# A change to a kernel

A Trainium2 kernel in Tile for eight cores. Each change is traced through the code before it is run; then its result is given, and at the end why.

## The inputs

From the reference program:

~~~python
D_MODEL = 2048
BATCH = 1
SEQ = 512
DEPTH = 1
GRID_W = 64
MIX_WIDTH = D_MODEL
MLA_HEADS = 8
MLA_NOPE = 128
MLA_ROPE = 64
MLA_V = 128
MLA_Q_RANK = 512
MLA_KV_RANK = 256
ROPE_THETA = 10000.0
NA_HEADS = 8
NA_HEAD_DIM = 128
NA_ROWS_MAX = 8
NA_COLS = 16
D_FF = 4 * D_MODEL
Q_BLOCK = 128
NORM_EPS = 1e-6
MLA_WIDTH = MLA_HEADS * MLA_V
NA_WIDTH = NA_HEADS * NA_HEAD_DIM
MLA_QK = MLA_NOPE + MLA_ROPE
IN_COLS = MLA_Q_RANK + MLA_KV_RANK + MLA_ROPE + 3 * NA_WIDTH
kernel_name = "hybrid_mla_natten_sqrelu_block"
_drawn_inputs = setup_float32
def setup_float32(seed: int = 0) -> dict:
    key = jax.random.key(0)
    ks = jax.random.split(key, 20)
    f32 = jnp.float32
    def nrm(k, shape, scale):
        return jax.random.normal(k, shape, f32) * scale
    def gain(k, n):
        return 1.0 + 0.02 * jax.random.normal(k, (DEPTH, n), f32)
    return {
        "x": jax.random.normal(ks[0], (BATCH, SEQ, D_MODEL), f32),
        "attn_norm_g": gain(ks[1], D_MODEL),
        "w_in": nrm(ks[2], (DEPTH, D_MODEL, IN_COLS), D_MODEL ** -0.5),
        "q_norm_g": gain(ks[3], MLA_Q_RANK),
        "w_uq": nrm(ks[4], (DEPTH, MLA_Q_RANK, MLA_HEADS * MLA_QK), MLA_Q_RANK ** -0.5),
        "kv_norm_g": gain(ks[5], MLA_KV_RANK),
        "w_ukv": nrm(ks[6], (DEPTH, MLA_KV_RANK, MLA_HEADS * (MLA_NOPE + MLA_V)), MLA_KV_RANK ** -0.5),
        "na_rpb": nrm(ks[7], (DEPTH, NA_HEADS, 2 * NA_ROWS_MAX - 1, 2 * NA_COLS - 1), 0.5),
        "mla_out_norm_g": gain(ks[8], MLA_WIDTH),
        "na_out_norm_g": gain(ks[9], NA_WIDTH),
        "w_out": nrm(ks[10], (DEPTH, MIX_WIDTH, D_MODEL), MIX_WIDTH ** -0.5),
        "mlp_norm_g": gain(ks[11], D_MODEL),
        "w_ff1": nrm(ks[12], (DEPTH, D_MODEL, D_FF), D_MODEL ** -0.5),
        "w_ff2": nrm(ks[13], (DEPTH, D_FF, D_MODEL), (1.5 * D_FF) ** -0.5),
        "final_norm_g": 1.0 + 0.02 * jax.random.normal(ks[14], (D_MODEL,), f32),
    }
def setup_float32(seed=0):
    import zlib
    import numpy as np
    out = dict(_drawn_inputs(seed))
    spreads = {}
    factors = {'q_norm_g': 5.861,
     'kv_norm_g': 3.314,
     'mla_out_norm_g': 5.713,
     'na_out_norm_g': 5.424,
     'mlp_norm_g': 4.31,
     'final_norm_g': 2.8}
    for name, (base, spread) in spreads.items():
        noise = np.random.default_rng([zlib.crc32(name.encode()), seed]).standard_normal(out[name].shape)
        drawn = base * np.exp(spread * noise) if base else spread * noise
        out[name] = __import__('jax').numpy.asarray(drawn.astype(out[name].dtype))
    for name, factor in factors.items():
        out[name] = (out[name] * factor).astype(out[name].dtype)
    return out
def setup_inputs():
    return {k: jnp.asarray(v).astype(jnp.bfloat16) for k, v in setup_float32(0).items()}
~~~

## The kernel

This version passes the check below. Parts that the changes do not touch are left out, as marked.

~~~python
import numpy as np
import ml_dtypes
import concourse.bass as bass
from concourse import mybir
BF = mybir.dt.bfloat16
F32 = mybir.dt.float32
ACT = mybir.ActivationFunctionType
ALU = mybir.AluOpType
AX = mybir.AxisListType
ALL = ("core_a", "core_b", "hbm")
EPS = 1e-6
NEG = -1e30
# ... lines 13 to 24 left out
def _constants():
    bf = ml_dtypes.bfloat16
    p = np.arange(128)
    ident = np.eye(128)
    flip = ((p[:, None] // 64 == p[None, :] // 64) & (p[:, None] % 64 + p[None, :] % 64 == 63)) * 1.0
    half = 32
    inv = 10000.0 ** (-np.arange(half, dtype=np.float64) / half)
    ang = inv[:, None] * np.arange(512)[None, :]
    cos64 = np.concatenate([np.cos(ang)] * 2, 0)
    sin64 = np.concatenate([np.sin(ang)] * 2, 0)
    cs = np.concatenate([cos64, sin64], 0)
    cos2 = np.concatenate([cos64, cos64], 0)
    sin2 = np.concatenate([sin64, sin64], 0)
    dup = np.zeros((128, 128))
    rot = np.zeros((128, 128))
    for m in range(128):
        k = m % 64
        dup[k, m] = 1.0
        if k < 32:
            rot[32 + k, m] = -1.0
        else:
            rot[k - 32, m] = 1.0
    u = p % 64
    c = 63 - u
    start = np.clip(c - 8, 0, 48)
    cp = np.arange(64)
    inw = (cp[None, :] >= start[:, None]) & (cp[None, :] < start[:, None] + 16)
    m01 = inw * 1.0
    mneg = np.where(inw, 0.0, NEG)
    sel = np.zeros((128, 64))
    for q in range(128):
# ... lines 56 to 70 stand in the diff
    out = outs[0]
    ident_np, pack_np = _constants()
# ... lines 73 to 81 stand in the diff
    from contextlib import ExitStack
    def after(dma, other):
        tc.add_manual_dep(
            dma.ins, other.ins.name, mybir.DependencyInfo(mybir.DependencyClass.Sync, mybir.DependencyReason.DATA), reason="turn"
        )
    with ExitStack() as es:
        per = es.enter_context(tc.sbuf_pool(name="per", bufs=1))
        work = es.enter_context(tc.sbuf_pool(name="work", bufs=2))
        psA = es.enter_context(tc.psum_pool(name="psA", bufs=1))
        psS = es.enter_context(tc.psum_pool(name="psS", bufs=3))
        psT = es.enter_context(tc.psum_pool(name="psT", bufs=1))
        es.enter_context(tc.manual_schedule())
        arena = es.enter_context(tc.sbuf_pool(name="arena", bufs=1))
        def at(kb, shape, dt, name):
            return arena.tile(shape, dt, name=name, tag=name, offset=kb * 1024)
# ... lines 97 to 101 left out
        def turn():
            turns[0] ^= 1
            return tpp[:, turns[0], :]
        ident = per.tile([128, 128], BF, name="ident")
        pack = per.tile([128, NPK], BF, name="pack")
        off = 0
        pk = {}
        for n, wd in PACK:
            pk[n] = pack[:, off : off + wd]
            off += wd
        warm = at(40, [128, 512], BF, "warm")
        nc.vector.memset(warm[:], 0.0)
        ones = per.tile([128, 128], BF, name="ones")
        nc.vector.memset(ones[:], 1.0)
        eps = per.tile([128, 1], F32, name="eps")
        nc.vector.memset(eps[:], EPS)
        zero = per.tile([128, 1], F32, name="zero")
        nc.vector.memset(zero[:], 0.0)
        w1 = per.tile([128, 16, 1024], BF, name="w1")
        wo = at(72, [128, 16, 256], BF, "wo")
# ... lines 122 to 128 stand in the diff
        x2r = [per.tile([128, 8, 64], BF, name=f"x2r{h}") for h in range(2)]
        xss_all = per.tile([128, 8, 4], F32, name="xss_all")
# ... lines 131 to 137 stand in the diff
        T2 = per.tile([128, 14, 64], BF, name="T2")
        T2r = per.tile([128, 468], BF, name="T2r")
# ... lines 140 to 146 stand in the diff
            nc.scalar.activation(dst, src, ACT.Ln, bias=eps[:] if bias is None else bias, scale=1.0 / n)
# ... lines 148 to 164 stand in the diff
        nc.gpsimd.memset(rp[:], 0.0)
        nc.gpsimd.dma_start(out=rp[:, 48 : 48 + 465], in_=ins["na_rpb"][0, 0].rearrange("a b -> (a b)").rearrange("(o f) -> o f", o=1))
        nc.gpsimd.dma_start(out=rpb_d[:, :], in_=rp[:])
        def load_in(dst, col, lo, hi):
            return nc.sync.dma_start(
# ... lines 170 to 212 stand in the diff
                inc = cc.remote_dma_broadcast_einops(dst[:], src, remote_sem=sem, repeat=pat)
            else:
                inc = cc.remote_dma_broadcast_einops(dst[:], src, remote_sem=sem, rearrange=rearrange)
# ... lines 216 to 230 stand in the diff
            if gate is not None:
                after(d, gate)
            if len(seq) >= depth:
# ... lines 234 to 240 stand in the diff
        for r2_ in range(2):
            base = rpb_d[:, :]
            src = bass.AP(tensor=base.tensor, offset=(1 - r2_) * 31, ap=[[1, 64], [1, 468]])
# ... lines 244 to 249 stand in the diff
        load(g_fin[:], bass.AP(tensor=ins["final_norm_g"], offset=0, ap=[[256, 8], [0, 16], [1, 256]]))
        def load_w1(b, gate=None):
            for i in range(2):
                load(
                    w1[:, 8 * i : 8 * i + 8, b * 256 : (b + 1) * 256],
                    ins["w_ff1"][0, i * 1024 : (i + 1) * 1024, b * 256 : (b + 1) * 256].rearrange("(k p) e -> p k e", p=128),
                    gate,
                )
        qT = per.tile([128, 512], BF, name="qT")
        kT = per.tile([128, 512], BF, name="kT")
        nv = per.tile([128, 4, 128], BF, name="nv")
        qacc = psA.tile([128, 512], F32, name="qacc", tag="A1")
# ... lines 262 to 316 stand in the diff
        qn = at(8, [128, 512], BF, "qn")
        qr = at(9, [128, 512], BF, "qr")
        kn = at(10, [128, 512], BF, "kn")
        mv = at(11, [128, 4, 128], BF, "mv")
        krope = at(12, [128, 512], BF, "krope")
# ... lines 322 to 363 stand in the diff
        def softmax(sps, key, scale=None):
            nm = work.tile([128, 1], F32, name="nm", bufs=4)
            nc.vector.tensor_reduce(nm[:], sps[:], AX.X, ALU.max, negate=True)
            P = work.tile([128, 512], BF, name="P", bufs=3)
            sm = work.tile([128, 1], F32, name="sm", bufs=4)
            if scale is None:
                nc.scalar.activation(P[:], sps[:], ACT.Exp, bias=nm[:], accum_out=sm[:])
            else:
                nc.vector.tensor_tensor(nm[:], nm[:], scale, ALU.mult)
                nc.scalar.activation(P[:], sps[:], ACT.Exp, bias=nm[:], scale=scale, accum_out=sm[:])
            Pt[key] = (P, sm)
        def S_m(i):
            sps = psS.tile([128, 512], F32, name="sps", tag="S")
            nc.tensor.matmul(sps[:], qn[:, i * 128 : (i + 1) * 128], kn[:], start=True, stop=False)
            nc.tensor.matmul(sps[:], qr[:, i * 128 : (i + 1) * 128], krope[:], start=False, stop=True)
            softmax(sps, ("m", i), scale=rq[:, 0, i : i + 1])
        def S_n(i):
            sps = psS.tile([128, 512], F32, name="sps", tag="S")
            nc.tensor.matmul(sps[:], pk["flip"], T2[:, 6 - 2 * i : 14 - 2 * i, :].rearrange("p a b -> p (a b)"), start=True, stop=False)
            nc.tensor.matmul(sps[:], qT[:, i * 128 : (i + 1) * 128], kT[:], start=False, stop=True)
            softmax(sps, ("n", i))
        def B(kind, i):
            P, sm = Pt[kind, i]
            rs = work.tile([128, 1], F32, name="rs")
            nc.vector.reciprocal(rs[:], sm[:])
            nc.vector.tensor_scalar(P[:], P[:], rs[:], None, ALU.mult)
        def Tr(kind, i):
            P, sm = Pt.pop((kind, i))
            PT = PTm if kind == "m" else PTn
            tp = turn()
            for k in range(4):
                nc.tensor.transpose(tp[:, k * 128 : (k + 1) * 128], P[:, k * 128 : (k + 1) * 128], ident[:])
            nc.scalar.copy(PT[:, :, i * 128 : (i + 1) * 128], tp.rearrange("p (k q) -> p k q", k=4))
        sqs = {}
        def PV(kind, h, tag):
            v, PT, g, dst = (mv, PTm, gT[:, 24:25], a_all[h]) if kind == "m" else (nv, PTn, gT[:, 25:26], n_all[h])
            ops = psA.tile([128, 256], F32, name=f"{kind}ps", tag=tag)
            for k in range(4):
                nc.tensor.matmul(ops[:], v[:, k, :], PT[:, k, h * 256 : h * 256 + 256], start=k == 0, stop=k == 3)
            oT = per.tile([128, 256], BF, name=f"{kind}T{h}")
            nc.vector.tensor_scalar(oT[:], ops[:], g, None, ALU.mult)
            sq = per.tile([128, 256], BF, name=f"{kind}sq{h}")
            nc.scalar.activation(sq[:], ops[:], ACT.Square)
            sqs[kind, h] = sq
            return bcast(dst, oT[:])
        def Row(kind, h):
            dst = (ass_all if kind == "m" else nss_all)[h]
            sps = psS.tile([128, 256], F32, name="sps", tag="S")
            nc.tensor.matmul(sps[0:1, :], ones[:, 0:1], sqs[kind, h][:], start=True, stop=True)
            row = per.tile([1, 256], BF, name=f"{kind}row{h}")
            nc.vector.tensor_copy(row[:], sps[0:1, :])
            bcast(dst, row[:], "R p f -> S (R p) f")
        def vproj(lo, hi):
            for k in range(lo, hi):
                for t in range(4):
                    nc.tensor.matmul(vacc[:, t * 128 : (t + 1) * 128], xT[:, k, t * 128 : (t + 1) * 128], wqkv[2][:, k, :], start=(k == 0 and t == 0), stop=(k == 15 and t == 3), skip_group_check=True)
        def row_rms(rows, name):
            bps = psS.tile([128, 256], F32, name="sps", tag="S")
            nc.tensor.matmul(bps[:], ones[0:8, :], rows[:], start=True, stop=True)
            r = per.tile([128, 256], F32, name=name)
            inv_rms(r[:], bps[:], 1024)
            return r
        def wide(r):
            return r[:].unsqueeze(1).broadcast_to([128, 2, 256])
        def out_a(h, tag):
            psa = psA.tile([128, 2, 256], F32, name="psa", tag=tag)
            for m in range(2):
                for k in range(8):
                    nc.tensor.matmul(psa[:, m, :], wo[:, k, m * 128 : (m + 1) * 128], a_all[h][:, k, :], start=k == 0, stop=k == 7)
            return psa
        def base_x(h, psa, rab):
            t1 = work.tile([128, 2, 256], F32, name="t1")
            nc.vector.tensor_tensor(t1[:], psa[:], wide(rab), ALU.mult)
            b_ = at(40 + 2 * h, [128, 2, 256], F32, f"bx{h}")
            nc.vector.tensor_tensor(b_[:], t1[:], xTo[:, :, h * 256 : (h + 1) * 256], ALU.add)
            g_ = at(44 + 2 * h, [128, 2, 256], F32, f"gx{h}")
            for m in range(2):
                nc.scalar.activation(g_[:, m, :], b_[:, m, :], ACT.Copy, scale=gT[:, 26 + m : 27 + m])
            return b_, g_
        def norm_n(h):
            rnb = row_rms(nss_all[h], f"rnb{h}")
            rng = at(36 + 2 * h, [128, 2, 256], F32, f"rng{h}")
            for m in range(2):
                nc.vector.tensor_scalar(rng[:, m, :], rnb[:], gT[:, 26 + m : 27 + m], None, ALU.mult)
            return rnb, rng
        def out_n(h, tags, rng):
# ... lines 450 to 452 left out
            for m in range(2):
                ps = psA.tile([128, 256], F32, name="psn", tag=tags[m])
                for k in range(8):
                    nc.tensor.matmul(ps[:], wo[:, 8 + k, m * 128 : (m + 1) * 128], n_all[h][:, k, :], start=k == 0, stop=k == 7)
                t2 = work.tile([128, 256], F32, name="t2")
                nc.vector.tensor_tensor(t2[:], ps[:], rng[:, m, :], ALU.mult)
                nc.vector.tensor_tensor(x2g[:, m, :], t2[:], gx[h][:, m, :], ALU.add)
                sent.append(bcast(x2T[h][m], x2g[:, m, :]))
                psn.append(ps)
            return psn, sent[1]
        x2qs = []
        x2bs = []
        def own_x2(h, psn, rnb):
            t1 = work.tile([128, 2, 256], F32, name="t1")
            for m in range(2):
                nc.vector.tensor_tensor(t1[:, m, :], psn[m][:], rnb[:], ALU.mult)
            x2b = per.tile([128, 8, 2, 2, 16], BF, name=f"x2b{h}")
            x2q = per.tile([128, 2, 256], BF, name=f"x2q{h}")
            r4 = lambda ap: ap.rearrange("p (t s j) -> p t s j", t=2, s=8)
            for m in range(2):
                ov = x2b[:, :, m, :, :].rearrange("p s t j -> p t s j")
                nc.vector.tensor_tensor(ov, r4(t1[:, m, :]), r4(bx[h][:, m, :]), ALU.add)
                nc.scalar.activation(r4(x2q[:, m, :]), ov, ACT.Square)
# ... lines 476 to 511 stand in the diff
        Tr("n", 0)
        vproj(11, 13)
        B("n", 1)
        S_n(3)
# ... lines 516 to 523 stand in the diff
        PV("n", 0, "A0")
        Tr("n", 3)
        psa0 = out_a(0, "A1")
        Row("n", 0)
        PV("n", 1, "A3")
        rab1 = row_rms(ass_all[1], "rab1")
        psa1 = out_a(1, "A2")
        load_w1(1)
        bx[0], gx[0] = base_x(0, psa0, rab0)
        Row("n", 1)
        rnb0, rng0 = norm_n(0)
        psn0, x2_sent0 = out_n(0, ("A0", "A3"), rng0)
        bx[1], gx[1] = base_x(1, psa1, rab1)
        rnb1, rng1 = norm_n(1)
        psn1, x2_sent1 = out_n(1, ("A1", "A2"), rng1)
# ... lines 539 to 542 left out
        for h in range(2):
            bcast(x2r[h], x2bs[h][:].rearrange("p s m t j -> p s (m t j)"), rearrange="R p S f -> S p R f")
        w2 = at(0, [128, 8, 2048], BF, "w2")
        w23 = ins["w_ff2"][0].rearrange("(k p) e -> p k e", p=128)
# ... lines 547 to 549 left out
        hT = at(32, [128, 8, 512], BF, "hT")
        recv = [at(48 + 4 * t, [128, 2048], BF, f"recv{t}") for t in range(4)]
        fin = [at(64 + 4 * t, [128, 8, 256], BF, f"fin{t}") for t in range(4)]
        ff = 2
        def bank(shape):
            nonlocal ff
            ff += 1
            return psA.tile(shape, F32, name="ffp", tag=f"A{ff % 4}")
        for h in range(2):
            for g in range(2):
                if g == 0 and h == 0:
                    pss = [psS.tile([128, 256], F32, name="ffs", tag="S") for _ in range(3)]
                    pss += [psA.tile([128, 256], F32, name="ffp", tag="A0")]
                else:
                    pss = [bank([128, 256]) for _ in range(4)]
                order = [(q, m) for m in range(2) for q in range(4)] if h == 0 and g == 0 else [(q, m) for q in range(4) for m in range(2)]
                for q, m in order:
                    mt = 4 * g + q
                    ps = pss[q]
                    for k in range(8):
                        nc.tensor.matmul(ps[:], w1[:, 2 * k + m, mt * 128 : (mt + 1) * 128], x2T[h][m][:, k, :], start=m == 0 and k == 0, stop=m == 1 and k == 7)
                    if m == 1:
                        rl = work.tile([128, 256], F32, name="rl")
                        nc.scalar.activation(rl[:], ps[:], ACT.Relu)
                        nc.vector.tensor_tensor(hT[:, mt, h * 256 : (h + 1) * 256], rl[:], rl[:], ALU.mult)
                if h == 0 and g == 0:
                    xsp = psS.tile([128, 4], F32, name="xsp", tag="S")
                    for t in range(4):
                        for m in range(2):
                            nc.tensor.matmul(xsp[:, t : t + 1], x2qs[t // 2][:, m, (t % 2) * 128 : (t % 2) * 128 + 128], ones[:, 0:1], start=m == 0, stop=m == 1)
                    xss = per.tile([128, 4], F32, name="xss")
                    nc.vector.tensor_copy(xss[:], xsp[:])
                    bcast(xss_all, xss[:])
                    c1.__exit__(None, None, None)
        r2 = per.tile([128, 4], F32, name="r2")
        nc.vector.tensor_reduce(r2[:], xss_all[:].rearrange("p r t -> p t r"), AX.X, ALU.add)
        nc.vector.tensor_scalar(r2[:], r2[:], 1.0 / 2048, EPS, ALU.mult, ALU.add)
        nc.vector.reciprocal(r2[:], r2[:])
        x2o = []
        for h in range(2):
            o_ = per.tile([128, 8, 4, 32], BF, name=f"x2o{h}")
            nc.gpsimd.memset(o_[:], 0.0)
            for par in range(2):
                nc.gpsimd.tensor_copy(
                    o_[:, par::2, :, par * 16 : par * 16 + 16],
                    x2r[h][:, par::2, :].rearrange("p r (q j) -> p r q j", j=16),
                )
            x2o.append(o_)
        c2 = tc.collective(replica_groups=G, shared_outs=[r[:] for r in recv] + [f[:] for f in fin], sems=13)
        cc = c2.__enter__()
        s2 = cc.sems
        zt_ = {}
        def residual(t):
            z = psS.tile([128, 256], F32, name="z", tag="S")
            for c in range(4):
                for kk in range(4):
                    nc.tensor.matmul(
                        z[32 * c : 32 * c + 32, (kk % 2) * 128 : (kk % 2) * 128 + 128],
                        x2o[t // 2][:, 2 * c + kk // 2, 2 * (kk % 2) + t % 2, :], ident[:], start=kk == 0, stop=False, skip_group_check=True,
                    )
            zt_[t] = z
        def arrive(t, lo, hi):
            z = zt_[t]
            for half in range(2):
                for c in range(lo, hi):
                    nc.tensor.matmul(
                        z[32 * c : 32 * c + 32, :], pk["sel"][:, 32 * half : 32 * half + 32],
                        recv[t][:, c * 512 + half * 256 : c * 512 + half * 256 + 256], start=False, stop=half == 1, skip_group_check=True,
                    )
        grpf = per.tile([128, 128], F32, name="grpf")
        nc.gpsimd.tensor_copy(grpf[:], pk["grp"])
        def squares(t):
            junk = work.tile([128, 256], BF, name="zjunk")
            zs = work.tile([128, 1], F32, name="zs")
            nc.scalar.activation(junk[:], zt_[t][:], ACT.Square, accum_out=zs[:])
            return zs
        def finish(t, zs):
            zt = psS.tile([128, 1], F32, name="zt", tag="S")
            nc.tensor.matmul(zt[:, 0:1], grpf[:], zs[:], start=True, stop=True)
            rf = work.tile([128, 1], F32, name="rf")
            inv_rms(rf[:], zt[:, 0:1], 2048)
            o = work.tile([128, 256], BF, name="o")
            nc.vector.scalar_tensor_tensor(o[:], zt_[t][:], rf[:], g_fin[:], ALU.mult, ALU.mult)
            return o
        def gather(t, o):
            parts = 1 if t < 3 else 2
            n = 128 // parts
            for i in range(parts):
                dst = fin[t][:, 8 // parts * i : 8 // parts * (i + 1), :]
                sem = s2[8 + t + i]
                inc = cc.remote_dma_broadcast_einops(dst, o[n * i : n * i + n, :], remote_sem=sem, repeat="R (c p) f -> S (R p) c f", sizes={"c": 8 // parts})
                cc.wait_inc(sem, inc, acquire=[dst])
# ... lines 642 to 644 left out
        for t in range(4):
            y = work.tile([128, 2048], BF, name="y")
            pieces = (2, 4) if t < 3 else (3, 4)
            lo = 0
            for c in range(4):
                if t == 3 and c == 3:
                    for half in range(2):
                        lo_, hi_ = c * 512 + half * 256, c * 512 + half * 256 + 256
                        ps = bank([128, 256])
# ... lines 654 to 656 left out
                    sl = slice(c * 512, (c + 1) * 512)
                    sem = s2[2 * t + 1]
                    inc = cc.remote_dma_broadcast_einops(recv[t][:, sl], y[:, sl], remote_sem=sem, rearrange="R (S p) f -> S (R p) f")
                    cc.wait_inc(sem, inc, acquire=[recv[t][:, sl]])
                    continue
                ps = bank([128, 512])
                for k in range(8):
                    nc.tensor.matmul(ps[:], hT[:, k, t * 128 : (t + 1) * 128], w2[:, k, c * 512 : (c + 1) * 512], start=k == 0, stop=k == 7)
                sl = slice(c * 512, (c + 1) * 512)
# ... lines 666 to 669 left out
                if c + 1 in pieces:
                    sl = slice(lo * 512, (c + 1) * 512)
                    sem = s2[2 * t + pieces.index(c + 1)]
                    inc = cc.remote_dma_broadcast_einops(recv[t][:, sl], y[:, sl], remote_sem=sem, rearrange="R (S p) f -> S (R p) f")
                    cc.wait_inc(sem, inc, acquire=[recv[t][:, sl]])
                    lo = c + 1
# ... lines 676 to 685 left out
~~~

## The check

Each version is built for the chip and then run in the instruction-level simulator with its race detector on. The run must end, and the outputs must be finite and agree with the reference within bounds. A version can fail by a data race, a semaphore race, a deadlock, NaN or inf, wrong values, a read of memory that it has not written, or a refusal by the build. The simulator fills memory that was never written with NaN and refuses most reads of bytes that still belong to an earlier tile. Tile gives a tile its slot at its first write; tiles of one tag take their slots in the order in which the code first writes them, while other ready work may be reordered; a deadlock over slots is found when the kernel is built.

## Change 1, to the kernel above

~~~diff
--- before.py
+++ after.py
@@ -56,15 +56,16 @@
         sel[q, q % 16] = 1.0
         sel[q, 48 + q % 16] = 1.0
     grp = (p[:, None] % 16 == p[None, :] % 16) * 1.0
-    s2 = np.stack([p < 4, (p >= 4) & (p < 6)], 1) * 1.0
-    skv = np.repeat(s2[:, 1:2], 128, 1)
+    h2, g4 = p // 4, p % 4
+    s2 = np.stack([(h2 == hh) & sel_ for hh in range(2) for sel_ in (g4 < 2, g4 == 2)], 1) * 1.0
+    skv = np.concatenate([np.repeat(s2[:, 1:2], 128, 1), np.repeat(s2[:, 3:4], 128, 1)], 1)
     bfpack = np.concatenate([dup, rot, s2, skv, cos2, sin2, cs, flip, m01, mneg, sel, grp], 1).astype(bf)
     return ident.astype(bf), bfpack
-PACK = (("dup", 128), ("rot", 128), ("s2", 2), ("skv", 128), ("cos2", 512), ("sin2", 512), ("cs", 512),
+PACK = (("dup", 128), ("rot", 128), ("s2", 4), ("skv", 256), ("cos2", 512), ("sin2", 512), ("cs", 512),
         ("flip", 128), ("m01", 64), ("mneg", 64), ("sel", 64), ("grp", 128))
-PACK0 = 386
-PACKC = 1410
-PACK1 = 1922
+PACK0 = 516
+PACKC = 1540
+PACK1 = 2052
 def kernel(tc, ins, outs):
     nc = tc.nc
     G = [list(range(8))]
@@ -73,9 +74,9 @@
     ident_d = nc.inline_tensor(ident_np, name="ident_c")
     pack_d = nc.inline_tensor(pack_np, name="pack_c")
     NPK = pack_np.shape[1]
-    pid = nc.sync.partition_id()
+    pid = nc.sync.snap(nc.sync.partition_id())
     pid_v = nc.vector.partition_id()
-    pid_g = nc.gpsimd.partition_id()
+    pid_a = nc.scalar.partition_id()
     rpb_d = nc.dram_tensor("rpb_pad", [1, 576], BF)
     x3 = ins["x"][0].rearrange("(t p) d -> p t d", p=128)
     w_in = ins["w_in"][0]
@@ -122,7 +123,8 @@
         lat_all = at(48, [128, 8, 512], BF, "lat_all")
         n_all = [at(56 + 4 * h, [128, 8, 256], BF, f"n_all{h}") for h in range(2)]
         a_all = [at(64 + 4 * h, [128, 8, 256], BF, f"a_all{h}") for h in range(2)]
-        lss_all = per.tile([8, 512], BF, name="lss_all")
+        lss_all = per.tile([8, 256], BF, name="lss_all")
+        ms_all = per.tile([128, 8, 2], F32, name="ms_all")
         nss_all = [per.tile([8, 256], BF, name=f"nss_all{h}") for h in range(2)]
         ass_all = [per.tile([8, 256], BF, name=f"ass_all{h}") for h in range(2)]
         x2T = [[per.tile([128, 8, 256], BF, name=f"x2T{h}{m}") for m in range(2)] for h in range(2)]
@@ -131,7 +133,7 @@
         graw = per.tile([16, 128], BF, name="graw")
         graw2 = per.tile([32, 128], BF, name="graw2")
         gT = per.tile([128, 32], F32, name="gT")
-        gcol = per.tile([128, 1], F32, name="gcol")
+        gcol = per.tile([128, 2], F32, name="gcol")
         g_fin = per.tile([128, 256], BF, name="g_fin")
         wuq = per.tile([128, 4, 256], BF, name="wuq")
         wukv = per.tile([128, 2, 256], BF, name="wukv")
@@ -140,7 +142,7 @@
         rp = per.tile([1, 576], BF, name="rp")
         xTo = per.tile([128, 2, 512], F32, name="xTo")
         xown = per.tile([128, 4, 256], BF, name="xown")
-        ss = per.tile([128, 4, 4], F32, name="ss")
+        ss = per.tile([128, 2, 5], F32, name="ss")
         rx = per.tile([128, 4], F32, name="rx")
         rb = per.tile([128, 512], F32, name="rb")
         def inv_rms(dst, src, n, bias=None):
@@ -148,17 +150,24 @@
             nc.scalar.activation(dst, dst, ACT.Exp, scale=-0.5)
         xn = at(0, [128, 4, 2048], BF, "xn")
         xT = at(16, [128, 16, 512], BF, "xT")
-        wl = at(32, [128, 16, 128], BF, "wl")
+        wl = at(72, [128, 16, 256], BF, "wl")
         wqkv = [at(36 + 4 * j, [128, 16, 128], BF, f"wn{j}") for j in range(3)]
         nc.gpsimd.memset(graw2[:], 1.0)
-        nc.sync.dma_start(out=ident[:], in_=ident_d[:, :])
+        chunks = ((0, 2), (2, 6), (6, 10), (10, 14), (14, 16))
+        x_in = ins["x"][0]
+        nc.scalar.dma_start(out=ident[:], in_=ident_d[:, :])
         nc.scalar.dma_start(out=graw[:], in_=ins["attn_norm_g"][0].rearrange("(k p) -> k p", p=128))
+        for lo, hi in chunks:
+            nc.scalar.dma_start(
+                out=wl[:, lo:hi, :],
+                in_=w_in[lo * 128 : hi * 128, bass.ds(pid_a % 4 * 256, 256)].rearrange("(k p) e -> p k e", p=128),
+            )
         for name, lo, hi in (("q_norm_g", 16, 20), ("kv_norm_g", 20, 22), ("mla_out_norm_g", 24, 25), ("na_out_norm_g", 25, 26), ("mlp_norm_g", 26, 28)):
             nc.gpsimd.dma_start(out=graw2[lo:hi, :], in_=ins[name][0].rearrange("(k p) -> k p", p=128))
         c1 = tc.collective(
             replica_groups=G,
-            shared_outs=[t[:] for t in (lat_all, lss_all, *n_all, *a_all, *nss_all, *ass_all, *x2T[0], *x2T[1], *x2r, xss_all)],
-            sems=17,
+            shared_outs=[t[:] for t in (lat_all, lss_all, ms_all, *n_all, *a_all, *nss_all, *ass_all, *x2T[0], *x2T[1], *x2r, xss_all)],
+            sems=18,
         )
         cc = c1.__enter__()
         slots = iter(cc.sems)
@@ -170,43 +179,58 @@
                 out=dst[:, lo:hi, :],
                 in_=w_in[lo * 128 : hi * 128, bass.ds(pid * 128 + col, 128)].rearrange("(k p) e -> p k e", p=128),
             )
-        for lo, hi in ((0, 4), (4, 8), (8, 12), (12, 16)):
-            nc.sync.dma_start(out=xn[:, :, lo * 128 : hi * 128], in_=x3[:, :, lo * 128 : hi * 128])
-            if hi % 4 == 0:
-                load_in(wl, 0, hi - 4, hi)
+        def load_x(other, lo, hi):
+            row = pid // 4 * 256
+            if other:
+                row = 256 - row
+            return nc.sync.dma_start(
+                out=xn[:, 2 * other : 2 * other + 2, lo * 128 : hi * 128],
+                in_=x_in[bass.ds(row, 256), lo * 128 : hi * 128].rearrange("(t p) d -> p t d", p=128),
+            )
+        for lo, hi in chunks:
+            load_x(0, lo, hi)
         uq3 = ins["w_uq"][0].rearrange("(k p) e -> p k e", p=128)
         nc.sync.dma_start(out=wuq[:, :, 0:192], in_=uq3)
         nc.sync.dma_start(out=wukv[:], in_=ins["w_ukv"][0].rearrange("(k p) e -> p k e", p=128))
         nc.sync.dma_start(out=pack[:, 0:PACK0], in_=pack_d[:, 0:PACK0])
-        load_in(wqkv[0], 832, 0, 8)
-        nc.sync.dma_start(out=pack[:, PACK0:PACKC], in_=pack_d[:, PACK0:PACKC])
-        load_in(wqkv[0], 832, 8, 16)
         wps = psS.tile([128, 512], F32, name="wps", tag="S")
         for i in range(9):
             nc.tensor.matmul(wps[:], warm[:, 0:128], warm[:], start=True, stop=True)
         gps = turn()[:, 0:16]
         nc.tensor.transpose(gps, graw[:], ident[0:16, 0:16])
         nc.vector.tensor_copy(gT[:, 0:16], gps)
-        zacc = psA.tile([128, 512], F32, name="zacc", tag="A0")
+        zacc = [psA.tile([128, 256], F32, name=f"zacc{m}", tag=f"A{3 * m}") for m in range(2)]
         def latent(k):
-            nc.tensor.matmul(zacc[:], wl[:, k, :], xT[:, k, :], start=k == 0, stop=k == 15)
-        def square_x(c, t):
-            junk = work.tile([128, 512], BF, name="junk")
-            nc.scalar.activation(junk[:], xn[:, t, c * 512 : (c + 1) * 512], ACT.Square, accum_out=ss[:, t, c : c + 1])
+            for m in range(2):
+                nc.tensor.matmul(zacc[m][:], wl[:, k, m * 128 : (m + 1) * 128], xT[:, k, 0:256], start=k == 0, stop=k == 15)
+        def square_x(c):
+            lo, hi = chunks[c]
+            for t in range(2):
+                junk = work.tile([128, 512], BF, name="junk")
+                nc.scalar.activation(junk[:, 0 : (hi - lo) * 128], xn[:, t, lo * 128 : hi * 128], ACT.Square, accum_out=ss[:, t, c : c + 1])
+        def flip_x(k, other, on_act=False):
+            tp = psS.tile([128, 256], BF, name="xtp", tag="S")
+            for t in range(2):
+                nc.tensor.transpose(tp[:, t * 128 : (t + 1) * 128], xn[:, 2 * other + t, k * 128 : (k + 1) * 128], ident[:])
+            dst = xT[:, k, 256 * other : 256 * other + 256]
+            if on_act:
+                nc.scalar.activation(dst, tp[:], ACT.Copy, scale=gT[:, k : k + 1])
+            else:
+                nc.vector.tensor_scalar(dst, tp[:], gT[:, k : k + 1], None, ALU.mult)
         for k in range(16):
-            square_x(k // 4, k % 4)
-            tp = psS.tile([128, 512], BF, name="xtp", tag="S")
-            for t in range(4):
-                nc.tensor.transpose(tp[:, t * 128 : (t + 1) * 128], xn[:, t, k * 128 : (k + 1) * 128], ident[:])
-            nc.vector.tensor_scalar(xT[:, k, :], tp[:], gT[:, k : k + 1], None, ALU.mult)
+            for c, (lo, hi) in enumerate(chunks):
+                if lo == k:
+                    square_x(c)
+            flip_x(k, 0)
             if k >= 2:
                 latent(k - 2)
+            if k == 9:
+                gps2 = turn()[:, 0:32]
+                nc.tensor.transpose(gps2, graw2[:], ident[0:32, 0:32])
+                nc.vector.tensor_copy(gT[:, 16:32], gps2[:, 16:32])
+                nc.vector.tensor_copy(gcol[:], gT[:, bass.ds(pid_v % 4 * 2 + 16, 2)])
         latent(14)
-        gps2 = turn()[:, 0:32]
-        nc.tensor.transpose(gps2, graw2[:], ident[0:32, 0:32])
         latent(15)
-        nc.vector.tensor_copy(gT[:, 16:32], gps2[:, 16:32])
-        nc.vector.tensor_copy(gcol[:], gT[:, bass.ds(pid_v + 16, 1)])
         def bcast(dst, src, pat="R p f -> S p R f", rearrange=None):
             sem = next(slots)
             if rearrange is None:
@@ -216,15 +240,16 @@
             trig = cc.last_trigger
             cc.wait_inc(sem, inc, acquire=[dst[:]])
             return trig
-        zl = per.tile([128, 512], BF, name="zl")
-        ms = per.tile([128, 4], F32, name="ms")
-        nc.vector.tensor_reduce(ms[:], ss[:], AX.X, ALU.add)
-        zl_done = nc.vector.tensor_scalar(zl[:], zacc[:], gcol[:], None, ALU.mult)
-        lat_sent = bcast(lat_all, zl[:])
-        nc.gpsimd.tensor_copy(xown[:], xn[:, :, bass.ds(pid_g * 256, 256)])
-        inv_rms(rx[:], ms[:], 2048)
-        zsq = per.tile([128, 512], BF, name="zsq")
-        nc.scalar.activation(zsq[:], zacc[:], ACT.Square)
+        zl = per.tile([128, 2, 256], BF, name="zl")
+        mso = per.tile([128, 2], F32, name="mso")
+        nc.vector.tensor_reduce(mso[:], ss[:], AX.X, ALU.add)
+        bcast(ms_all, mso[:])
+        nc.scalar.activation(zl[:, 1, :], zacc[1][:], ACT.Copy, scale=gcol[:, 1:2])
+        zl_done = nc.vector.tensor_scalar(zl[:, 0, :], zacc[0][:], gcol[:, 0:1], None, ALU.mult)
+        lat_sent = bcast(lat_all, zl[:].rearrange("p m f -> p (m f)"))
+        zsq = per.tile([128, 2, 256], BF, name="zsq")
+        for m in range(2):
+            nc.scalar.activation(zsq[:, m, :], zacc[m][:], ACT.Square)
         seq = []
         def load(out_, in_, gate=None, depth=2):
             d = nc.sync.dma_start(out=out_, in_=in_)
@@ -234,7 +259,13 @@
                 after(d, seq[-depth])
             seq.append(d)
             return d
-        after(nc.sync.dma_start(out=pack[:, PACKC:PACK1], in_=pack_d[:, PACKC:PACK1]), zl_done)
+        for i in range(2):
+            d = load_x(1, 8 * i, 8 * i + 8)
+            if i == 0:
+                after(d, zl_done)
+        nc.sync.dma_start(out=pack[:, PACK0:PACK1], in_=pack_d[:, PACK0:PACK1])
+        for i in range(2):
+            load_in(wqkv[0], 832, 8 * i, 8 * i + 8)
         for i in range(2):
             load_in(wqkv[1], 832 + 1024, 8 * i, 8 * i + 8)
         nc.sync.dma_start(out=pack[:, PACK1:NPK], in_=pack_d[:, PACK1:NPK])
@@ -244,6 +275,7 @@
             nc.sync.dma_start(out=T2r[r2_ * 64 : (r2_ + 1) * 64], in_=src)
         for i in range(2):
             load_in(wqkv[2], 832 + 2048, 8 * i, 8 * i + 8)
+        nc.sync.dma_start(out=xown[:], in_=x3[:, :, bass.ds(pid * 256, 256)])
         wo3 = ins["w_out"][0].rearrange("(k p) e -> p k e", p=128)
         for i in range(2):
             load(wo[:, 8 * i : 8 * i + 8, :], wo3[:, 8 * i : 8 * i + 8, :])
@@ -262,55 +294,52 @@
         def proj(acc, j, lo, hi):
             for k in range(lo, hi):
                 nc.tensor.matmul(acc[:], wqkv[j][:, k, :], xT[:, k, :], start=k == 0, stop=k == 15)
+        zrp = psS.tile([128, 256], F32, name="zrp", tag="S")
+        for m in range(2):
+            nc.tensor.matmul(zrp[0:1, :], ones[:, 0:1], zsq[:, m, :], start=m == 0, stop=m == 1)
+        zrow = per.tile([1, 256], BF, name="zrow")
+        nc.vector.tensor_copy(zrow[:], zrp[0:1, :])
+        bcast(lss_all, zrow[:], "R p f -> S (R p) f")
+        wps2 = psS.tile([128, 512], F32, name="wps", tag="S")
+        for i in range(6):
+            nc.tensor.matmul(wps2[:], warm[:, 0:128], warm[:], start=True, stop=True)
+        nc.vector.tensor_scalar(wuq[:, :, 192:224], wuq[:, :, 160:192], -1.0, None, ALU.mult)
+        nc.vector.tensor_copy(wuq[:, :, 224:256], wuq[:, :, 128:160])
+        ms = per.tile([128, 4], F32, name="ms")
+        nc.vector.tensor_copy(ms[:].rearrange("p (h t) -> p h t", h=2), ms_all[:, 0::4, :])
+        inv_rms(rx[:], ms[:], 2048)
         exq = per.tile([128, 4], F32, name="exq")
         nc.vector.tensor_scalar(exq[:], ms[:], EPS / 2048, EPS * EPS, ALU.mult, ALU.add)
+        des = []
+        for t in range(4):
+            de = work.tile([128, 128], BF, name="de", bufs=4)
+            nc.vector.tensor_scalar(de[:], ident[:], exq[:, t : t + 1], 256.0, ALU.mult, ALU.mult)
+            des.append(de)
         his = []
-        for t in range(2):
+        for t in range(4):
             hi = work.tile([128, 128], BF, name="dhi", bufs=4)
             lo = work.tile([128, 128], BF, name="dlo", bufs=4)
             nc.vector.tensor_scalar(hi[:], ident[:], rx[:, t : t + 1], None, ALU.mult)
             nc.vector.scalar_tensor_tensor(lo[:], ident[:], rx[:, t : t + 1], hi[:], ALU.mult, ALU.subtract)
             his.append((hi, lo))
-        proj(qacc, 0, 0, 5)
-        zrp = psS.tile([128, 512], F32, name="zrp", tag="S")
-        nc.tensor.matmul(zrp[0:1, :], ones[:, 0:1], zsq[:], start=True, stop=True)
-        zrow = per.tile([1, 512], BF, name="zrow")
-        nc.vector.tensor_copy(zrow[:], zrp[0:1, :])
-        bcast(lss_all, zrow[:], "R p f -> S (R p) f")
-        for t in range(2, 4):
-            hi = work.tile([128, 128], BF, name="dhi", bufs=4)
-            lo = work.tile([128, 128], BF, name="dlo", bufs=4)
-            nc.vector.tensor_scalar(hi[:], ident[:], rx[:, t : t + 1], None, ALU.mult)
-            nc.vector.scalar_tensor_tensor(lo[:], ident[:], rx[:, t : t + 1], hi[:], ALU.mult, ALU.subtract)
-            his.append((hi, lo))
-        proj(qacc, 0, 5, 8)
-        rps = psS.tile([128, 512], F32, name="rps", tag="S")
-        for t, (hi, lo) in enumerate(his):
-            sl = rps[:, t * 128 : (t + 1) * 128]
-            nc.tensor.matmul(sl, ones[:], hi[:], start=t == 0, stop=False, skip_group_check=True)
-            nc.tensor.matmul(sl, ones[:], lo[:], start=False, stop=t == 3, skip_group_check=True)
-        nc.scalar.copy(rb[:], rps[:])
-        des = []
-        for t in range(4):
-            de = work.tile([128, 128], BF, name="de", bufs=4)
-            nc.vector.tensor_scalar(de[:], ident[:], exq[:, t : t + 1], 256.0, ALU.mult, ALU.mult)
-            des.append(de)
-        proj(qacc, 0, 8, 10)
-        for m in range(2):
-            tp = turn()
-            for t in range(4):
-                nc.tensor.transpose(tp[:, t * 128 : (t + 1) * 128], xown[:, t, m * 128 : (m + 1) * 128], ident[:])
-            nc.scalar.copy(xTo[:, m, :], tp)
         kvb = psA.tile([128, 512], F32, name="kvb", tag="A0")
         for t in range(4):
             nc.tensor.matmul(kvb[:, t * 128 : (t + 1) * 128], ones[:], des[t][:], start=t == 0, stop=False, skip_group_check=True)
-        proj(qacc, 0, 10, 12)
-        nc.vector.tensor_scalar(wuq[:, :, 192:224], wuq[:, :, 160:192], -1.0, None, ALU.mult)
-        nc.vector.tensor_copy(wuq[:, :, 224:256], wuq[:, :, 128:160])
-        cosr = at(13, [128, 512], BF, "cosr")
-        sinr = at(14, [128, 512], BF, "sinr")
-        nc.gpsimd.tensor_tensor(cosr[:], pk["cos2"], rb[:], ALU.mult)
-        nc.gpsimd.tensor_tensor(sinr[:], pk["sin2"], rb[:], ALU.mult)
+        def lat(j):
+            return lat_all[:, j // 2 :: 4, (j % 2) * 256 : (j % 2) * 256 + 256]
+        def row_rx():
+            rps = psS.tile([128, 512], F32, name="rps", tag="S")
+            for t, (hi, lo) in enumerate(his):
+                sl = rps[:, t * 128 : (t + 1) * 128]
+                nc.tensor.matmul(sl, ones[:], hi[:], start=t == 0, stop=False, skip_group_check=True)
+                nc.tensor.matmul(sl, ones[:], lo[:], start=False, stop=t == 3, skip_group_check=True)
+            nc.scalar.copy(rb[:], rps[:])
+        def own_x():
+            for m in range(2):
+                tp = turn()
+                for t in range(4):
+                    nc.tensor.transpose(tp[:, t * 128 : (t + 1) * 128], xown[:, t, m * 128 : (m + 1) * 128], ident[:])
+                nc.scalar.copy(xTo[:, m, :], tp)
         win = T2r[:]
         win = bass.AP(tensor=win.tensor, offset=win.offset, ap=[win.ap[0], [31, 14], [1, 64]])
         nc.gpsimd.tensor_tensor(T2[:], win, pk["mneg"].unsqueeze(1).broadcast_to([128, 14, 64]), ALU.add)
@@ -322,42 +351,50 @@
         k1 = at(32, [128, 512], F32, "k1")
         k2 = at(34, [128, 512], F32, "k2")
         kx = psS.tile([128, 512], F32, name="kx", tag="S")
-        nc.tensor.matmul(kx[:], pk["dup"][0:64, :], lat_all[0:64, 6, :], start=True, stop=True)
+        nc.tensor.matmul(kx[:], pk["dup"][0:64, :], lat(6)[0:64], start=True, stop=True)
         kr = psS.tile([128, 512], F32, name="kr", tag="S")
-        nc.tensor.matmul(kr[:], pk["rot"][0:64, :], lat_all[0:64, 6, :], start=True, stop=True)
-        nc.vector.tensor_tensor(k1[:], kx[:], cosr[:], ALU.mult)
-        nc.vector.tensor_tensor(k2[:], kr[:], sinr[:], ALU.mult)
-        nc.vector.tensor_tensor(krope[:], k1[:], k2[:], ALU.add)
-        nc.tensor.matmul(kvb[:], pk["skv"][0:8, :], lss_all[:], start=False, stop=True, skip_group_check=True)
-        rkvb = at(0, [128, 512], F32, "rkvb")
-        inv_rms(rkvb[:], kvb[:], 256, bias=zero[:])
+        nc.tensor.matmul(kr[:], pk["rot"][0:64, :], lat(6)[0:64], start=True, stop=True)
         qps = psA.tile([128, 512], F32, name="qps", tag="A2")
         for k in range(4):
-            nc.tensor.matmul(qps[:], wuq[:, k, 0:128], lat_all[:, k, :], start=k == 0, stop=k == 3)
+            nc.tensor.matmul(qps[:], wuq[:, k, 0:128], lat(k), start=k == 0, stop=k == 3)
         nc.scalar.copy(qn[:], qps[:])
+        row_rx()
+        for hh in range(2):
+            nc.tensor.matmul(kvb[:, hh * 256 : hh * 256 + 256], pk["skv"][0:8, hh * 128 : hh * 128 + 128], lss_all[:], start=False, stop=hh == 1, skip_group_check=True)
+        rkvb = at(32, [128, 512], F32, "rkvb")
+        inv_rms(rkvb[:], kvb[:], 256, bias=zero[:])
         kps = psA.tile([128, 512], F32, name="kps", tag="A3")
         for k in range(2):
-            nc.tensor.matmul(kps[:], wukv[:, k, 0:128], lat_all[:, 4 + k, :], start=k == 0, stop=k == 1)
+            nc.tensor.matmul(kps[:], wukv[:, k, 0:128], lat(4 + k), start=k == 0, stop=k == 1)
+        q2ps = psS.tile([128, 512], F32, name="q2ps", tag="S")
+        for k in range(4):
+            nc.tensor.matmul(q2ps[:], wuq[:, k, 128:256], lat(k), start=k == 0, stop=k == 3)
+        nc.vector.tensor_tensor(k1[:], kx[:], pk["cos2"], ALU.mult)
+        nc.vector.tensor_tensor(k2[:], kr[:], pk["sin2"], ALU.mult)
+        nc.vector.tensor_tensor(k1[:], k1[:], k2[:], ALU.add)
+        nc.vector.tensor_tensor(qr[:], q2ps[:], pk["cs"], ALU.mult)
         nc.vector.tensor_tensor(kn[:], kps[:], rkvb[:], ALU.mult)
+        nc.vector.tensor_tensor(krope[:], k1[:], rb[:], ALU.mult)
         stp = psS.tile([128, 8], F32, name="stp", tag="S")
         for t in range(4):
-            nc.tensor.matmul(stp[:, 2 * t : 2 * t + 2], lss_all[:, t * 128 : (t + 1) * 128], pk["s2"][0:8, :], start=True, stop=True)
+            nc.tensor.matmul(stp[:, 2 * t : 2 * t + 2], lss_all[:, (t % 2) * 128 : (t % 2) * 128 + 128], pk["s2"][0:8, (t // 2) * 2 : (t // 2) * 2 + 2], start=True, stop=True)
         rq = per.tile([128, 2, 4], F32, name="rq")
         st3 = stp[:].rearrange("p (t j) -> p j t", j=2)
         nc.vector.scalar_tensor_tensor(rq[:, 0, :], st3[:, 0, :], 1.0 / 512, exq[:], ALU.mult, ALU.add)
         nc.vector.scalar_tensor_tensor(rq[:, 1, :], st3[:, 1, :], 1.0 / 256, exq[:], ALU.mult, ALU.add)
         inv_rms(rq[:], rq[:], 1, bias=zero[:])
-        q2ps = psS.tile([128, 512], F32, name="q2ps", tag="S")
-        for k in range(4):
-            nc.tensor.matmul(q2ps[:], wuq[:, k, 128:256], lat_all[:, k, :], start=k == 0, stop=k == 3)
-        nc.vector.tensor_tensor(qr[:], q2ps[:], pk["cs"], ALU.mult)
         nc.vector.tensor_scalar(rq[:, 0, :], rq[:, 0, :], 192 ** -0.5, None, ALU.mult)
         vps = psA.tile([128, 512], F32, name="vps", tag="A2")
         for t in range(4):
             for k in range(2):
-                nc.tensor.matmul(vps[:, t * 128 : (t + 1) * 128], lat_all[:, 4 + k, t * 128 : (t + 1) * 128], wukv[:, k, 128:256], start=k == 0, stop=k == 1)
+                nc.tensor.matmul(
+                    vps[:, t * 128 : (t + 1) * 128], lat_all[:, (t // 2) * 4 + 2, k * 256 + (t % 2) * 128 : k * 256 + (t % 2) * 128 + 128],
+                    wukv[:, k, 128:256], start=k == 0, stop=k == 1,
+                )
         for t in range(4):
             nc.scalar.activation(mv[:, t, :], vps[:, t * 128 : (t + 1) * 128], ACT.Copy, scale=rq[:, 1, t : t + 1])
+        for k in range(8):
+            flip_x(k, 1, k % 2 == 0)
         PTm = at(0, [128, 4, 512], BF, "PTm")
         PTn = at(4, [128, 4, 512], BF, "PTn")
         Pt = {}
@@ -476,36 +513,44 @@
             x2qs.append(x2q)
             x2bs.append(x2b)
         bx, gx = [None] * 2, [None] * 2
-        proj(qacc, 0, 12, 16)
+        hv = pid_v // 4 * 256
+        def unrotate(dst, acc, scale):
+            for o, pos in ((0, hv), (1, 256 - hv)):
+                sl = bass.ds(pos, 256)
+                nc.vector.scalar_tensor_tensor(dst[:, sl], acc[:, 256 * o : 256 * o + 256], scale, rb[:, sl], ALU.mult, ALU.mult)
         S_m(0)
         S_m(1)
         S_m(2)
-        kacc = psA.tile([128, 512], F32, name="kacc", tag="A0")
-        proj(kacc, 1, 0, 7)
+        for k in range(8, 16):
+            flip_x(k, 1, k % 2 == 0)
+        proj(qacc, 0, 0, 6)
         B("m", 0)
         Tr("m", 0)
-        nc.vector.scalar_tensor_tensor(qT[:], qacc[:], 128 ** -0.5, rb[:], ALU.mult, ALU.mult)
-        proj(kacc, 1, 7, 10)
+        proj(qacc, 0, 6, 10)
         B("m", 1)
         Tr("m", 1)
         B("m", 2)
         S_m(3)
-        proj(kacc, 1, 10, 12)
+        proj(qacc, 0, 10, 13)
         Tr("m", 2)
-        PV("m", 0, "A1")
-        proj(kacc, 1, 12, 16)
+        PV("m", 0, "A3")
+        kacc = psA.tile([128, 512], F32, name="kacc", tag="A0")
+        proj(qacc, 0, 13, 16)
         B("m", 3)
-        nc.vector.tensor_tensor(kT[:], kacc[:], rb[:], ALU.mult)
+        unrotate(qT, qacc, 128 ** -0.5)
         Tr("m", 3)
+        proj(kacc, 1, 0, 8)
+        PV("m", 1, "A1")
+        Row("m", 0)
+        proj(kacc, 1, 8, 16)
+        unrotate(kT, kacc, 1.0)
+        Row("m", 1)
         vacc = psA.tile([128, 512], F32, name="vacc", tag="A2")
         vproj(0, 5)
         S_n(0)
-        PV("m", 1, "A3")
         S_n(1)
-        Row("m", 0)
         vproj(5, 8)
         S_n(2)
-        Row("m", 1)
         load_w1(0)
         vproj(8, 11)
         B("n", 0)
@@ -516,8 +561,14 @@
         Tr("n", 1)
         vproj(13, 16)
         B("n", 2)
-        for t in range(4):
-            nc.scalar.activation(nv[:, t, :], vacc[:, t * 128 : (t + 1) * 128], ACT.Copy, scale=rx[:, t : t + 1])
+        tv = pid_v // 4 * 2
+        for o, pos in ((0, tv), (1, 2 - tv)):
+            sl = bass.ds(pos, 2)
+            nc.vector.tensor_tensor(
+                nv[:, sl, :], vacc[:, 256 * o : 256 * o + 256].rearrange("p (t e) -> p t e", t=2),
+                rx[:, sl].unsqueeze(2).broadcast_to([128, 2, 128]), ALU.mult,
+            )
+        own_x()
         Tr("n", 2)
         rab0 = row_rms(ass_all[0], "rab0")
         B("n", 3)
~~~

### Trace

1. Hunks in order.
 - Constants: `s2` goes to 4 columns and `skv` to 256; `PACK`, `PACK0`, `PACKC` and `PACK1` shift.
 - Ids: `pid` is snapped, `pid_a` is new, `pid_g` goes.
 - Buffers: `lss_all` becomes [8,256], `ms_all` is new, `gcol` becomes [128,2], `ss` becomes [128,2,5].
 - `wl` doubles and moves from arena 32 to 72. Its loads and `ident` move to the ACT queue. `sems` goes 17 to 18.
 - x is loaded as own half (`load_x(0,…)`) then other half (`load_x(1,…)`). `zacc` becomes two [128,256] tiles, tags A0 and A3. `flip_x` transposes one half through tag S.
 - `ms` is now broadcast. `zl` and `zsq` get an m dimension. `xown` comes by DMA.
 - The rms work moves; `cosr`/`sinr` go; `row_rx` and `own_x` are functions.
 - `rkvb` moves from arena 0 to 32. `q2ps` moves up. `flip_x(k, 1)` runs for k 0..7 after `mv`.
 - In the main order, `flip_x(k, 1)` for k 8..15 follows `S_m(0..2)`, `proj(qacc…)` follows that, and `unrotate` replaces the plain scaling.
 - `nv` uses dynamic slices.

2. Constants. 128+128+4+256 = 516 = `PACK0`; plus 1024 = 1540 = `PACKC`; plus 512 = 2052 = `PACK1`. With h2 = p//4, rows 0..7 cover two halves; `skv` columns 0..127 select row 2, columns 128..255 select row 6. `pk["s2"][0:8, 2*(t//2) : +2]` stays inside 4 columns. The arithmetic agrees.

3. Semaphores. `bcast` calls on `c1`: `ms_all`, `lat_all`, `lss_all`, two `n_all`, two `a_all`, two `nss_all`, two `ass_all`, four `x2T`, two `x2r`, `xss_all`: 3+2+2+2+2+4+2+1 = 18, equal to `sems=18`. Each takes its own slot from `slots`, so no two of these broadcasts share a semaphore here.

4. Does `ss` get fully written? Chunks c = 0..4 start at k = 0, 2, 6, 10, 14, and each writes `ss[:, t, c:c+1]` for t = 0, 1, giving all ten columns. `junk` is 512 wide and the widest chunk is 4*128 = 512. Closed by the loop bounds.

5. `wl` at 72: 16*256*2 = 8192 bytes, 72..80 KiB, the same bytes as `wo`. `wl` is last read by `latent(15)`; `wo` is loaded later and no `wl` reader depends on it. This reuse can be ordered.

6. `gcol` uses `gT[:, bass.ds(pid_v % 4 * 2 + 16, 2)]`. For core rank 3 that is columns 22..23, which `graw2` leaves at 1.0 through its memset. The copy `gT[:, 16:32]` precedes it, so the bytes are written.

7. PSUM tags. `zacc[0]` is A0 and `zacc[1]` A3; `kvb` takes A0 and `kps` A3 after the reads into `zl` and `zsq`. `qacc` holds A1 until `unrotate(qT…)`, and `PV("m", 1, "A1")` is written after that. `PV("m", 0, "A3")` follows `kn`. These tag orders have no reversal.

8. Arena bytes of `xn`. `xn = at(0, [128, 4, 2048], BF, "xn")`: 4*2048*2 = 16384 bytes, 0..16 KiB. Row index 0 is 0..4, 1 is 4..8, 2 is 8..12, 3 is 12..16. `load_x(1,…)` writes indices 2 and 3, so the other half sits at 8..16 KiB. Its readers are the transposes in `flip_x(k, 1)`: `xn[:, 2 * other + t, k * 128 : (k + 1) * 128]`.

9. Which tiles share those bytes? The unchanged lines give `qn` at 8, `qr` at 9, `kn` at 10, `mv` at 11 and `krope` at 12, each 1 KiB. `qn` covers index 2, columns 0..511, i.e. k 0..3; `kn` covers k 8..11 of index 2; `mv` k 12..15; `krope` k 0..3 of index 3. In the old code every `xn` reader (the transposes, the squares and the `xown` copy) preceded these writes. Is that still true?

10. It is not. The new text writes `nc.scalar.copy(qn[:], qps[:])`, then `qr`, `kn`, `krope` and `mv`, and only then runs `flip_x(k, 1, …)` for k 0..7; k 8..15 come after `S_m(0)`, `S_m(1)`, `S_m(2)`. So the first write of `qn` needs bytes of `xn` that later instructions still read. `qn` can get its place only when `xn` is released, and that release depends on all accessors, including the transpose of k = 15.

11. Could reordering pull all those transposes ahead of `qn`? They need nothing from `qn` directly: `xn`, `ident`, `gT`. But each goes through `xtp`, tag S, three slots, first written in code order. The order on tag S is: kx, kr, rps, q2ps, stp, xtp k 0..7, sps of `S_m(0)`, `S_m(1)`, `S_m(2)`, xtp k 8..15. The first write of `S_m(0)`'s sps is the matmul that reads `qn[:, 0:128]`. So xtp for k 8 cannot be first written before that matmul, the matmul waits for `qn`, `qn` waits for the release of `xn`, and that release waits for xtp k 8..15. The ring closes whatever else is reordered; `q2ps`, `qr` and `kn` stand in similar rings.

12. Could a partial release rescue it, since index 2 is only overwritten piece by piece? `qn` occupies k 0..3 of index 2, read by `flip_x(0..3, 1)`, after `qn` in the text. Even counting bytes alone, `kn` at 10..11 holds k 8..11, whose reads follow `S_m(0)`, which reads `kn`. The same ring closes through `kn`.

13. A second place: `rkvb` at 32..34 and `k1` at 32..34 (512*4 = 2048 bytes each). `rkvb` is first written by `inv_rms(rkvb…)`, then `k1` is first written, and `rkvb` is read after that by `kn`'s multiply on VectorE. In written order `k1` waits for a reader behind it in the same queue; the Trainium skill states that VectorE's queue is strict FIFO. If `kn`'s multiply could be moved ahead this ring would open, so it is weaker than step 11.

14. Remaining places. `unrotate` slices 0/256 and 256/0 cover all of `qT` and `kT`. The `nv` slices 0/2 cover t = 0..3. `lat(j)` with `j // 2 :: 4` picks ranks j//2 and j//2+4, two halves in global order. Nothing there fails earlier.

15. Weighing. The arena overlap of `xn` with `qn`/`kn` is certain on every schedule, since tag S forces `S_m` before the late transposes. Slots are resolved when the kernel is built, so the expected outcome is a slot deadlock there, before any value could come out wrong. Were the overlap not held back, the other half of x would be overwritten instead; that is the lesser possibility.

Verdict before the run: it deadlocks (chance of passing: 4 in 100).

### Result

The version deadlocked.

~~~text
concourse.bass_interp.DeadlockException: Deadlock detected!
Tile qn_417 (needed by I-433, InstTensorCopy from kernel.py::360) is waiting for a slot of tag 'qn' (without tag= or offset=, a tile's tag is its name) of pool 'arena' (bufs=1); live tiles on the bytes of that tag's free slots: xn_167.
Tile q2ps_452 (needed by I-453, InstMatmult from kernel.py::371) is waiting for a slot of tag 'S' of pool 'psS' (bufs=3); all of that tag's slots are held by kr_426, kx_424, rps_434.
If the tiles on a line above must be live at the same time, raise bufs= for their tag or give some of them another tag.
If tiles on the same bytes must be live at the same time, give one of them other bytes, for example with offset= or a larger ring window.
Core 0, ins I-443, InstTensorCopy from kernel.py::336 deadlocked waiting for instruction I-433, InstTensorCopy from kernel.py::360 to start in instruction I-443
Core 0, ins I-447, InstActivation from kernel.py::149 deadlocked waiting for instruction I-443, InstTensorCopy from kernel.py::336 to start in instruction I-447
Core 0, ins I-448, InstActivation from kernel.py::150 deadlocked waiting for instruction I-447, InstActivation from kernel.py::149 to complete in instruction I-448
Core 0, ins I-454, InstMatmult from kernel.py::371 deadlocked waiting for instruction I-453, InstMatmult from kernel.py::371 to start in instruction I-454
Core 0, ins I-455, InstMatmult from kernel.py::371 deadlocked waiting for instruction I-454, InstMatmult from kernel.py::371 to start in instruction I-455
Core 0, ins I-457, InstTensorTensor from kernel.py::372 deadlocked waiting for instruction I-447, InstActivation from kernel.py::149 to start in instruction I-457
Core 0, ins I-458, InstTensorTensor from kernel.py::373 deadlocked waiting for instruction I-457, InstTensorTensor from kernel.py::372 to start in instruction I-458
[cut]
~~~

## Trying a fix

Steps 8 to 11: I-433 wants `qn` while `xn_167` lives. Step 13: I-457, the `k1` multiply, awaits I-447, the first `rkvb` write, so `kx_424` keeps `q2ps_452` out. Each half of x needs its own lifetime, and `rkvb` other bytes.

~~~diff
--- before.py
+++ after.py
@@ -149,5 +149,5 @@
             nc.scalar.activation(dst, src, ACT.Ln, bias=eps[:] if bias is None else bias, scale=1.0 / n)
             nc.scalar.activation(dst, dst, ACT.Exp, scale=-0.5)
-        xn = at(0, [128, 4, 2048], BF, "xn")
+        xn = [at(8, [128, 2, 2048], BF, "xn0"), at(0, [128, 2, 2048], BF, "xn1")]
         xT = at(16, [128, 16, 512], BF, "xT")
         wl = at(72, [128, 16, 256], BF, "wl")
@@ -185,5 +185,5 @@
                 row = 256 - row
             return nc.sync.dma_start(
-                out=xn[:, 2 * other : 2 * other + 2, lo * 128 : hi * 128],
+                out=xn[other][:, :, lo * 128 : hi * 128],
                 in_=x_in[bass.ds(row, 256), lo * 128 : hi * 128].rearrange("(t p) d -> p t d", p=128),
             )
@@ -208,9 +208,9 @@
             for t in range(2):
                 junk = work.tile([128, 512], BF, name="junk")
-                nc.scalar.activation(junk[:, 0 : (hi - lo) * 128], xn[:, t, lo * 128 : hi * 128], ACT.Square, accum_out=ss[:, t, c : c + 1])
+                nc.scalar.activation(junk[:, 0 : (hi - lo) * 128], xn[0][:, t, lo * 128 : hi * 128], ACT.Square, accum_out=ss[:, t, c : c + 1])
         def flip_x(k, other, on_act=False):
             tp = psS.tile([128, 256], BF, name="xtp", tag="S")
             for t in range(2):
-                nc.tensor.transpose(tp[:, t * 128 : (t + 1) * 128], xn[:, 2 * other + t, k * 128 : (k + 1) * 128], ident[:])
+                nc.tensor.transpose(tp[:, t * 128 : (t + 1) * 128], xn[other][:, t, k * 128 : (k + 1) * 128], ident[:])
             dst = xT[:, k, 256 * other : 256 * other + 256]
             if on_act:
@@ -362,5 +362,5 @@
         for hh in range(2):
             nc.tensor.matmul(kvb[:, hh * 256 : hh * 256 + 256], pk["skv"][0:8, hh * 128 : hh * 128 + 128], lss_all[:], start=False, stop=hh == 1, skip_group_check=True)
-        rkvb = at(32, [128, 512], F32, "rkvb")
+        rkvb = at(13, [128, 512], F32, "rkvb")
         inv_rms(rkvb[:], kvb[:], 256, bias=zero[:])
         kps = psA.tile([128, 512], F32, name="kps", tag="A3")
~~~

The own half, at 8 to 16 KiB, is last read before `qn` to `krope` and `rkvb` at 13 to 15 take its bytes. The other half, at 0 to 8, is last read by the k = 15 flip, before `PTm` and `PTn` are written. `k1` has 32 to 34 alone, so `kx` drains. The arena does not grow. A left-out reader of `xn`, or a hidden fault in the late schedule or the dynamic slices, is the remaining risk; it looks modest. Chance of passing: 82 in 100.

The patched version passed the check.

The pass confirms that the two halves of x as separate tiles in exchanged places and `rkvb` at 13 KiB together cure the deadlock; neither move was run alone, and the patched version was not run on a chip. The patch gives up the two overlaps of bytes that closed the rings, the other half of x under `qn` to `krope` and `rkvb` under `k1`, and with the second the change's move of `rkvb` to 32 KiB; the rest of the change stays. The forecast's "`k1` has 32 to 34 alone" is false: `hT`, at 32 to 40 KiB, takes those bytes later, after the last use of `k1`.

## Why change 1 failed

Two rules decide the case, each with a chain that makes a reader of the earlier tile wait for the later tile's first write. The first comes from the code and the message: a tile gets its bytes only once the live tile on them is released, and one tile over both halves of x stays live until its last reader. In the kernel before the change every reader of `xn` preceded `qn`, which protected the same overlap.

The second rule covers the second fault, behind the first one: of tiles placed by offset that overlap, Tile keeps the first writes in program order, each waiting for the last use of the tiles written earlier on its bytes. `rkvb` is written first and last used by the `kn` product, which stands after the `k1` product. Before the change `rkvb` lay at 0 and `k1` at 32, so these two shared no byte.

On a chip. The build stops while the instructions are being ordered, so no program exists and nothing reaches a chip.

On a chip. The build stops while the instructions are being ordered, so no program exists and nothing reaches a chip.

The trace in hindsight. The forecast was right. Steps 8 to 11 decided it: the overlap at 8 KiB, then the ring through tag S. Step 13's second ring, through `k1` and `rkvb`, is real in the printed order, so it is stronger than the step rated it. It was not run apart from the first fault, and the patched version removes both. Step 12's question of a piecewise release is not settled by the message, since the readers of the bytes under `qn` also follow `qn`; its ring closes either way.

To carry over. When a change moves the readers of an arena tile later, list every tile at overlapping offsets that is first written after that arena tile, and check that its first write still comes after the last moved reader in code order. Where it does not, look for a chain that makes this reader wait for that first write, through data, slots of one tag or the order of an engine's queue: such a chain is the deadlock. Do the same for each tile that the change moves to another offset.
